# A change to a kernel

A Trainium2 kernel in raw Bass. Each change is traced through the code before it is run; then its result is given, and at the end why.

## The inputs

From the reference program:

~~~python
D_MODEL = 2048
BATCH = 1
SEQ = 256
DEPTH = 2
HEAD_DIM = 128
ATTN_WIDTH = D_MODEL // 2
N_Q_HEADS = ATTN_WIDTH // HEAD_DIM
N_KV_HEADS = max(1, N_Q_HEADS // 4)
GQA_GROUP = N_Q_HEADS // N_KV_HEADS
KV_WIDTH = N_KV_HEADS * HEAD_DIM
WINDOW = 128
BLOCK = 128
GMLP_WIDTH = D_MODEL - ATTN_WIDTH
GMLP_HEAD_DIM = 128
N_GMLP_HEADS = GMLP_WIDTH // GMLP_HEAD_DIM
CHUNK = 128
IN_WIDTH = ATTN_WIDTH + 2 * KV_WIDTH + 2 * GMLP_WIDTH
D_FF = 5632
CONV_WIDTH = 3
ROPE_THETA = 10000.0
EPS = 1e-6
MASK_VALUE = -1e30
DEPTH_2 = 1
CTX_LEN = 256
GRID_W = 64
N_MOD = 6
D_MIX = D_MODEL
HY_W = D_MIX // 2
HY_GROUPS = 8
HY_ORDER = 2
HY_PROJ = (HY_ORDER + 1) * HY_W
HY_CONV = 3
HY_POS_EMB = 33
HY_FILT_H = 64
HY_TARGET = 1e-2
HY_FAST = 0.3
HY_SLOW = 1.5
SSD_W = D_MIX - HY_W
SSD_HEADDIM = 64
SSD_HEADS = SSD_W // SSD_HEADDIM
SSD_GROUPS = 2
SSD_HPG = SSD_HEADS // SSD_GROUPS
SSD_STATE = 128
SSD_CONV = 3
SSD_CHUNK = 128
SSD_XBC = SSD_W + 2 * SSD_GROUPS * SSD_STATE
def setup_inputs(seed=0):
    out = dict(first_inputs(seed))
    for name, value in second_inputs(seed + 1).items():
        if name != "x":
            out[name + "_2"] = value
    return out
def setup_inputs(seed=0):
    import zlib
    import numpy as np
    out = dict(_drawn_inputs(seed))
    spreads = {}
    factors = {'norm1_g': 3.058,
     'q_norm_g': 8.0,
     'k_norm_g': 8.0,
     'sink': 8.0,
     'sgu_ln_g': 8.0,
     'sgu_ln_b': 8.0,
     'b_s': 7.067,
     'attn_out_g': 5.664,
     'sgu_out_g': 5.943,
     'norm2_g': 5.311,
     'conv_b': 8.0,
     'ctx_2': 6.403,
     'c_ctx_2': 8.0,
     'norm1_w_2': 11.172,
     'hy_conv_b_2': 37.171,
     'filt_freq_2': 2.672,
     'hy_norm_w_2': 56.856,
     'ssd_conv_b_2': 64.0,
     'ssd_d_2': 64.0,
     'ssd_norm_w_2': 56.0,
     'norm2_w_2': 11.215}
    for name, (base, spread) in spreads.items():
        noise = np.random.default_rng([zlib.crc32(name.encode()), seed]).standard_normal(out[name].shape)
        drawn = base * np.exp(spread * noise) if base else spread * noise
        out[name] = jnp.asarray(drawn.astype(out[name].dtype))
    for name, factor in factors.items():
        out[name] = (out[name] * factor).astype(out[name].dtype)
    return out
~~~

## The kernel

This version passes the check below. Parts that the changes do not touch are left out, as marked.

~~~python
import math
import numpy as np
D, TOK, TT, P = 2048, 256, 2, 128
KT = D // P
CH = 512
NS = 4
HD, NQ, NKV = 128, 8, 2
DFF = 5632
FT = DFF // P
NPAIR = DFF // CH
EPS = 1e-6
HYW = SSW = 1024
HY_EMB, HY_HID = 33, 64
NH, PH = 16, 64
# ... lines 15 to 46 left out
def program(nc, t, out):
# ... lines 48 to 63 left out
    raw, lo, hi, at_raw, at_hi = [], [], [], [], []
# ... lines 65 to 183 left out
    ctx_first = sbt("ctx_first", [P, TT, D], at=at_gv)
    ada_sum = [sbt("ada_sum0", [P, CH], at=at_sum0), sbt("ada_sum1", [P, CH], at=at_junk2)]
    cond_rows = sbt("cond_rows", [P, 2, P], at=at_sum0)
    ada_last = [sbt(f"ada_last{i}", [P, CH], at=at(60 + 2 * i)) for i in range(2)]
    ctx_sb = sbt("ctx_sb", [P, TT, D], at=at(88))
# ... lines 189 to 198 left out
    dtn = [sbt(f"dt_{n}", [P, 4, 32], at=at(54 + i / 2)) for i, n in enumerate(
        ("raw", "abs", "exp", "w", "w2", "series", "relu", "dt", "da", "cum", "wc"))]
# ... lines 201 to 220 left out
    g_rows = [sbt(f"g_rows{i}", [P, D], at=at(104)) for i in range(2)]
    g_diags = [sbt(f"g_diag{i}", [P, 4, P], at=(at_junk2, at_sum0)[i]) for i in range(2)]
    g_diag = g_diags[0]
    hid_h = sbt("hid_h", [P, KT, TOK], F32R, at(32))
    hid_l = sbt("hid_l", [P, KT, TOK], F32R, at(48))
    n2_f = sbt("n2_f", [P, KT, TOK], at=at(32))
    y2 = [sbt(f"y2_{i}", [P, TT, CH], at=at(88 + 4 * i)) for i in range(2)]
    res_t = [sbt(f"res_t{i}", [P, TT, CH], at=at(80 + 4 * i)) for i in range(2)]
    f_norm = sbt("f_norm", [P, D], at=at(64))
# ... lines 230 to 237 left out
    acc = [[ps(f"acc{p}{i}") for i in range(TT)] for p in range(2)]
# ... lines 239 to 248 stand in the diff
    x_in, ctx_loaded = [sem(f"x_in{c}") for c in range(4)], sem("ctx_loaded")
# ... lines 250 to 303 left out
    DN_KT = [8, 9, 0, 1, 2, 3, 4, 5, 6, 7, 10]
    ADA_LAYER, ADA_SINGLE, ADA_UP = 9, 2, 4
    ADA_BLOCK, ADA_GATE = 18, 20
# ... lines 307 to 352 left out
        count, last = {"in": (4, 7), "o": (16, 1), "dn": (DN, 4)}[stage]
# ... lines 354 to 383 left out
    DT = 3
    SHARED = 4
    FIRST = [0, 4, 8, 12] + [13 + 5 * c for c in range(8)]
    OUT0 = FIRST[-1] + 5
# ... lines 388 to 412 left out
    def ring(n, q=0):
        return n % NS, q * (MLP_L // NS) + (R2 + n // NS)
# ... lines 415 to 437 left out
    UNITS = numbered(order, UL + 2)
# ... lines 439 to 455 left out
    USES = {u: (p, counts[p] + i) for p in range(2) for i, u in enumerate(uses[p])}
    MLP_A = [counts[p] + len(uses[p]) for p in range(2)]
    side_uses = [[], []]
    for b in range(2):
        for s in range(8):
            side_uses[b] += [("h", s), ("dft", s)]
        side_uses[b] += (["cum"], ["dt"])[b] + [("state", d) for d in range(2)] + ([("ada", ADA_BLOCK), ("ada", ADA_BLOCK + 1)], [])[b] + ["CB"] + [("off", g, i) for g in range(2) for i in range(TT)]
# ... lines 463 to 470 left out
    w_in_b, w_out_b = t["w_in_2"][0], t["w_out_2"][0]
# ... lines 472 to 478 stand in the diff
        if n < 2:
# ... lines 480 to 492 left out
    block = block_guard.__enter__()
# ... lines 494 to 503 stand in the diff
        sp.dma_start(ident[:], t["ident"]).then_inc(ident_in, 16)
# ... lines 505 to 520 left out
        for l in range(2):
            def ada_load(a):
                piece(rows(w_ada2, a % 4 * CH, 4, (l * ADA_LAYER + a // 4) * CH), *place(ADA_AT[l, a]))
            for c, col in enumerate(IN_COLS):
                for what in IN_ORDER[c]:
                    n = int(what[1:])
                    if what[0] == "p":
                        piece(rows(w_in2, l * D + n * CH, 4, col), *product_place(l, "in", c, n))
# ... lines 529 to 544 left out
            for what in O_ORDER[0]:
                n = int(what[1:])
                if what[0] == "p":
                    c, k = O_SEQ[n]
                    piece(rows(w_o2, l * D + k * CH, 4, c * CH), *product_place(l, "o", 0, n))
                else:
                    ada_load(n)
            def load_pair(j, _, off, rb, i, q0, __):
                for what in UP_ORDER:
                    n = int(what[1:])
                    if what[0] == "p":
                        piece(rows(w_up2, l * D + n % 4 * CH, 4, j * CH + n // 4 * DFF), *up_place(off, rb, what))
# ... lines 557 to 586 left out
        def piece2(n, src):
            s, r = ring(n)
            piece(src, s, r)
        for k in range(2):
            piece2(k, rows(w_in_b, k * CH, 4, CHUNKS[0][0]))
# ... lines 592 to 594 left out
        def filter_load(s):
            o, ch = s // 4, slice(s % 4 * FC, (s % 4 + 1) * FC)
# ... lines 597 to 611 left out
        sp.wait_ge(sin_s, 2)
        filter_load(0)
# ... lines 614 to 622 stand in the diff
                if n < 2:
                    continue
                if s is None:
                    i, k = ADA2[n]
                    piece2(n, rows(w_ada2, k * CH, 4, i * CH))
                else:
                    piece2(n, rows(w_in_b, s * CH, 4, col))
                filter_moves(n)
        def out_piece(n):
            c, k = OUT[n]
            piece2(OUT0 + n, rows(w_out_b, k * CH, 4, c * CH))
# ... lines 634 to 640 stand in the diff
            for m in range(2):
                for q in range(4):
                    sp.dma_start(K[o][m][:, :, q * FC:(q + 1) * FC], k_store[4 * o + q, :, m]).then_inc(k_in[o], 16)
            if o == 0:
                sp.dma_start(idft[:], t["idft"]).then_inc(idft_in, 16)
        for n in range(2, 16):
# ... lines 647 to 649 left out
            if n == 8:
                sp.dma_start(f_norm[:], t["final_norm_w_2"].rearrange("(o n) -> o n", o=1).to_broadcast([P, D])).then_inc(fnorm_in, 16)
        with sp.Fori(0, 4) as q:
            r = sp.snap(q * (MLP_L // NS) + R2)
            for m, what in enumerate(MLP_ORDER):
                n = int(what[1:])
                c, k = n // NS % 4, n % NS
                if what[0] == "a":
                    src = rows(w_ada2, n * CH, 4, q * CH + ADA_GATE * CH)
                elif n < 16:
                    src = rows(w1_b, k * CH, 4, q * D + c * CH)
                else:
                    src = rows(w2_b, q * D + k * CH, 4, c * CH)
                piece(src, (MLP0 + m) % NS, r + (MLP0 + m) // NS)
# ... lines 664 to 669 left out
    def _(pool):
# ... lines 671 to 676 left out
        pool.sem_inc(one_s, 1)
# ... lines 678 to 692 left out
        root(22, x_rstd[:], x_ss[:], TT)
# ... lines 694 to 703 stand in the diff
                act_.wait_ge(t_full[b], k)
                for j in range(2):
                    kt = 2 * i + j
                    nc.scalar.activation(dst(kt), tb[b][:, j * TOK:(j + 1) * TOK], ACT.Copy,
                                         scale=table[:, col + kt:col + kt + 1]).then_inc(part_hi, 1)
        def chunk_hi(l, u0, c, col, dst):
            gained_hi(l, u0 + 2 * c, 4, col + 4 * c, lambda kt: dst(4 * c + kt))
        def layer_tables(l):
            act_.wait_ge(t_full[0], unit(l, U_TAB)[1])
            nc.scalar.activation(table[:, 0:T_CB], tb[0][:, 0:T_CB], ACT.Copy)
            nc.scalar.activation(table[:, T_CB:T_CW], tb[0][:, P:P + 88], ACT.Copy).then_inc(t_free[0], 1)
            act_.wait_ge(t_full[1], unit(l, U_TAB)[1])
            nc.scalar.activation(table[:, T_CW:].rearrange("p (k f) -> p k f", k=3),
                                 tb[1][:, 0:3 * P].rearrange("p (k f) -> p k f", k=3)[:, :, 0:88], ACT.Copy).then_inc(t_free[1], 1)
# ... lines 718 to 732 left out
        def whole_hi(names, full, dst, kt0):
            for i, u in enumerate(names):
                b, k = UNITS[u]
                act_.wait_ge(t_free[b], k + 1)
                two = slice(kt0 + 2 * i, kt0 + 2 * i + 2)
                nc.scalar.activation(dst[:, two], full[:, two], ACT.Copy).then_inc(part2_hi, 1)
# ... lines 739 to 752 left out
        def block_tables():
            for u, at_, n in (("tab", V_N1, V_CW), ("tab2", V_CW, 108)):
                b, k = UNITS[u]
                act_.wait_ge(t_full[b], k)
                nc.scalar.activation(table2[:, at_:at_ + n], tb[b][:, 0:n], ACT.Copy).then_inc(t_free[b], 1)
        act_.wait_ge(first_clear, 1)
        for r0, n, src in ((0, 16, t["c_2"][0]), (16, 16, t["c_ctx_2"])):
# ... lines 760 to 762 left out
        for dst, src in table_rows(0):
# ... lines 764 to 772 left out
        for l in range(2):
            def copy_turned(u, dst):
                b, k = unit(l, u)
                act_.wait_ge(t_full[b], k)
                nc.scalar.activation(dst, tb[b][:], ACT.Copy).then_inc(t_free[b], 1)
# ... lines 778 to 790 left out
            for c in range(7):
                for n in range(4):
# ... lines 793 to 809 left out
                    if (c, n) == (2, 2):
                        for i in range(TT):
                            b, k = unit(l, U_K + i)
                            act_.wait_ge(t_full[b], k)
                            nc.scalar.activation(heads(8, 2, i), tb[b][:, 0:256].rearrange("p (h q) -> p h q", h=2), ACT.Copy).then_inc(t_free[b], 1)
                    if (c, n) in ((3, 0), (4, 0)):
                        for i in range(TT):
                            b, k = unit(l, (U_QA, U_QB)[c - 3] + i)
                            act_.wait_ge(t_full[b], k)
                            nc.scalar.activation(heads(4 * (c - 3), 4, i), tb[b][:].rearrange("p (h q) -> p h q", h=4), ACT.Copy).then_inc(t_free[b], 1)
# ... lines 820 to 835 left out
                    if (c, n) == (6, 3):
# ... lines 837 to 843 stand in the diff
                    src, root = acc[p][i], x_rstd[:, i:i + 1]
                    if c == 0:
                        nc.scalar.activation(qk[:, i, 8:10].rearrange("p h d -> p (h d)"), src[:, 0:256], ACT.Copy, scale=root)
                        nc.scalar.activation(v_sb[:, i], src[:, 256:512], ACT.Copy, scale=root).then_inc(acc_free[p], 1)
                    elif c < 3:
                        nc.scalar.activation(qk[:, i, 4 * c - 4:4 * c].rearrange("p h d -> p (h d)"), src[:], ACT.Copy, scale=root).then_inc(acc_free[p], 1)
# ... lines 850 to 871 left out
            def centre(j, c):
                tk = l * (UL // 2) + j * 2 + (U_UP // 2 + 2 + c)
                for u in range(2):
# ... lines 875 to 877 left out
                    for f in range(2 * u, 2 * u + 2):
                        at = j * 4 + (44 * c + f)
# ... lines 880 to 886 stand in the diff
                tk = val(act_, l * (UL // 2) + j * 2 + (U_UP // 2 + 2))
                def split_up(n):
# ... lines 889 to 895 stand in the diff
                if before is None:
# ... lines 897 to 904 left out
                for k in range(TT):
                    nc.scalar.activation(y[0][:, k], acc[1 - l][k][:], ACT.Copy, scale=x_rstd[:, k:k + 1]).then_inc(acc_free[1 - l], 1)
# ... lines 907 to 915 left out
            def act_hi(i):
                ks = slice(4 * DN_KT[i], 4 * DN_KT[i] + 4)
                nc.scalar.activation(ah[:, ks], act[:, ks], ACT.Copy).then_inc(ah_s, 1)
# ... lines 919 to 945 left out
                        whole_hi([("ctx", 2 * (i - 6)), ("ctx", 2 * (i - 6) + 1)], hc_f, hc_h, 4 * (i - 6))
# ... lines 947 to 956 stand in the diff
            return a
# ... lines 958 to 967 left out
        def back2(n, s):
            for i in range(back_units((n, s))):
# ... lines 970 to 973 left out
                else:
                    nc.scalar.activation(conv_dest(n, s, i), tb[b][:], ACT.Silu if n < 3 else ACT.Copy).then_inc(t_free[b], 1)
        split_hi2(2)
        act_.wait_ge(rstd, 18)
        nc.scalar.activation(x_n[:, 0], x_sb[:, 0], ACT.Copy, scale=x_rstd[:, 0:1]).then_inc(xn_ready, 1)
        split_hi2(3)
        whole_features([("x", i) for i in range(8)], in_f, in_h)
        for j in range(12):
            for n, s in pieces_of(j):
                if n + 2 not in ADA2 and n + 2 >= NS:
                    split_hi2(n + 2)
                if s is None:
# ... lines 986 to 1007 left out
                if j == SHARED + 2 and s % 2 == 1:
                    for g in range(2):
                        act_.wait_ge(side_full[g], SIDE[g]["state", s // 2] + 1)
                        nc.scalar.activation(states[:, s // 2, g * CH:(g + 1) * CH], side[g][:], ACT.Copy).then_inc(side_free[g], 1)
            sl, r = ring(pieces_of(j)[-1][0])
            if j == DT:
                p, _ = USES["in", DT, "c"]
# ... lines 1015 to 1024 stand in the diff
                    if j >= SHARED + 6:
                        o = (j - SHARED - 6) * CH
                        a = nc.scalar.activation(zg[:, i, o:o + CH], acc[p][i][:], ACT.Silu)
                    else:
                        cols = 256 if (j, st_) == (2, "c") else CH
                        a = nc.scalar.activation(conv_buffers(j, st_)[0][:, i, 0:cols], acc[p][i][:, 0:cols], ACT.Copy)
# ... lines 1031 to 1041 left out
        def gate_diagonal(i):
            for f in range(4):
                a = nc.scalar.activation(g_diags[i % 2][:, f], ident[:], ACT.Copy, scale=mod[:, 32 + 4 * i + f, 0:1])
# ... lines 1045 to 1047 left out
        for i in range(4):
            b, k = UNITS["g", i]
            act_.wait_ge(t_full[b], k)
            nc.scalar.activation(g_rows[0][:, i * CH:(i + 1) * CH], tb[b][:], ACT.Copy).then_inc(t_free[b], 1)
# ... lines 1052 to 1058 left out
        for name, kt0, col in (("ssd", 8, V_SSD), ("hy", 0, V_HY)):
            if name == "hy":
                for n in (2, 3):
                    split_hi2(OUT0 + n)
            for i in range(4):
                b, k = UNITS[name, i]
                act_.wait_ge(t_full[b], k)
                for f in range(2):
                    kt = 2 * i + f
                    a = nc.scalar.activation(in_h[:, kt0 + kt], tb[b][:, f * TOK:(f + 1) * TOK], ACT.Copy, scale=table2[:, col + kt:col + kt + 1])
# ... lines 1069 to 1073 left out
        def scaled_chunk(c):
            for u in (2 * c, 2 * c + 1):
                b, k = UNITS["n2", u]
                act_.wait_ge(t_full[b], k)
                for f in range(2):
                    kt = 2 * u + f
                    a = nc.scalar.activation(n2_f[:, kt], tb[b][:, f * TOK:(f + 1) * TOK], ACT.Copy, scale=scale2[:, 2, kt:kt + 1])
                a.then_inc(t_free[b], 1)
        for n in range(16):
            if n >= 2:
                split_hi2(OUT0 + n + 2)
# ... lines 1085 to 1094 left out
        def hidden(q, last):
            kq = q * 4 if last else act_.snap(q * 4)
# ... lines 1097 to 1105 stand in the diff
                        if u == 0:
                            act_.wait_ge(hid_sq, kq + (c + 1))
                        nc.scalar.activation(hid_h[:, 4 * c + 2 * u:4 * c + 2 * u + 2].rearrange("p k n -> p (k n)"), y2[c % 2][:, u], ACT.Copy).then_inc(hid_hi, 1)
                if last and n >= 16 and n % NS == 3:
                    x_squares2(4 + (n - 16) // NS + 1, (n - 16) // NS)
                if n == MLP_DIAG:
                    act_.wait_ge(ada_mod, q + ADA_GATE)
                    for f in range(4):
                        kt = q * 4 + (4 * ADA_GATE + f)
                        a = nc.scalar.activation(g_diag[:, f], ident[:], ACT.Copy, scale=mod[:, ds(kt, 1), 0])
                    a.then_inc(gdiag_s, 1)
                if n == MLP_ROWS:
                    act_.wait_ge(gate_full, q + 1)
                    nc.scalar.activation(g_rows[1][:, ds(q * CH, CH)], side[1][:], ACT.Copy).then_inc(gate_rows, 1)
        with act_.Fori(0, 3) as q:
            hidden(q, False)
        hidden(3, True)
# ... lines 1123 to 1132 stand in the diff
                dve.wait_ge(part_hi, l * 48 + (h0 + 2 * i + 2))
                for j in range(2):
                    kt = 2 * i + j
                    last = nc.vector.scalar_tensor_tensor(
                        low(kt), tb[b][:, j * TOK:(j + 1) * TOK], table[:, col + kt:col + kt + 1],
                        high(kt).bitcast(F32), ALU.mult, ALU.subtract)
                last.then_inc(t_free[b], 1)
        def chunk_lo(l, u0, c, col, h0, low, high):
            gained_lo(l, u0 + 2 * c, 4, col + 4 * c, h0 + 4 * c, lambda kt: low(4 * c + kt), lambda kt: high(4 * c + kt))
        def normalise(sq):
# ... lines 1143 to 1145 left out
            nc.vector.tensor_scalar(x_ss[:], x_ss[:], 1.0 / D, EPS, ALU.mult, ALU.add).then_inc(stat, 1)
# ... lines 1147 to 1152 left out
                nc.vector.tensor_tensor(mod[:, ds(i * 4, 4), 0], side[0][:, 0:4], b_ada[:, ds(i * 4, 4)], ALU.add).then_inc(ada_mod, 1)
# ... lines 1154 to 1168 stand in the diff
        nc.vector.tensor_copy(b_ada[:], tb[1][:, 0:96]).then_inc(t_free[1], 1)
        dve.wait_ge(cond_s, 1)
        def whole(names, full, low, high, which, shift, kt0, done):
            def low_part(i):
                dve.wait_ge(part2_hi, done + i + 1)
                two = slice(kt0 + 2 * i, kt0 + 2 * i + 2)
                nc.vector.tensor_tensor(low[:, two], full[:, two], high[:, two].bitcast(F32), ALU.subtract).then_inc(part2_lo, 1)
# ... lines 1176 to 1186 left out
        def block_scales(which):
# ... lines 1188 to 1190 left out
            for m in which:
                kt, c, v = ((16, 0, V_N1), (16, 1, V_N1), (64, 0, V_N2))[m]
                nc.vector.scalar_tensor_tensor(scale2[:, m], mod[:, kt:kt + KT, c], 1.0, table2[:, v:v + KT], ALU.add, ALU.mult)
        def c_sums(dst, src, k0, n):
            for k in range(n):
                c = silu_c[:, 0, k0 + k:k0 + k + 1]
                if k0 + k == 0:
                    a = nc.vector.tensor_scalar(dst[:], src[:, k], c, None, ALU.mult)
                else:
                    a = nc.vector.scalar_tensor_tensor(dst[:], src[:, k], c, dst[:], ALU.mult, ALU.add)
                if k < n - 1:
                    dve.drain()
# ... lines 1203 to 1220 stand in the diff
            i, q = l * ADA_LAYER + a // 4, a % 4
            if (q, half) == (0, 0) and i > 0:
                modulate(i - 1, i - 1 < ADA_BOTH)
            ada_half(*place(ADA_AT[l, a]), q, half, 2 if i < ADA_BOTH else 1)
        def sine_argument(i):
# ... lines 1226 to 1236 left out
            nc.vector.tensor_scalar(hdn_n[:], hdn_n[:], 12582912.0, None, ALU.subtract)
# ... lines 1238 to 1242 left out
        for l in range(2):
# ... lines 1244 to 1408 left out
            for n in range(16):
# ... lines 1410 to 1419 left out
                if n in (2, 3):
                    k0 = 8 + 4 * (n - 2)
# ... lines 1422 to 1447 left out
            def up_pair(j, before, off, rb, i, q0, total):
                def split_up(n):
                    split_lo(*up_place(off, rb, f"p{n}"))
                def ada_up(m, half):
                    if total is not None and (m, half) == (0, 0):
                        modulate(total, l == 0)
                    ada_half(*up_place(off, rb, f"a{m}"), q0 + m, half, 2 - l)
                split_up(2)
                if before is None:
# ... lines 1457 to 1473 left out
            def act_lo(i):
                ks = slice(4 * DN_KT[i], 4 * DN_KT[i] + 4)
                dve.wait_ge(ah_s, l * DN + i + 1)
                nc.vector.tensor_tensor(al[:, ks], act[:, ks], ah[:, ks].bitcast(F32), ALU.subtract).then_inc(al_s, 1)
            act_lo(0)
            act_lo(1)
            for c in range(4):
                for i in range(DN):
# ... lines 1482 to 1492 left out
                    if (l, c, i) == (1, 1, DN - 1):
                        nc.vector.tensor_reduce(c_ss[:], c_parts[:], X_AXIS, ALU.add)
                        dve.drain()
                        nc.vector.tensor_scalar(c_ss[:], c_ss[:], 1.0 / D, EPS, ALU.mult, ALU.add).then_inc(stat, 1)
# ... lines 1497 to 1506 left out
            add_to_x(l, "dn", 3, DN - 1)
# ... lines 1508 to 1517 stand in the diff
            a.then_inc(diag_s, 1)
        def x_norm(sq, k):
# ... lines 1520 to 1523 left out
            nc.vector.tensor_scalar(x_ss[:], x_ss[:], 1.0 / D, EPS, ALU.mult, ALU.add).then_inc(stat, 1)
            dve.wait_ge(rstd, k)
        def taps2(n, s):
# ... lines 1527 to 1529 left out
            for u in range(tiles_of((n, s)) // 2):
                b, _ = UNITS["F", n, s, u]
# ... lines 1532 to 1581 left out
        def filter_taps(s):
# ... lines 1583 to 1592 left out
            nc.vector.tensor_tensor(flt_dif[:], flt_q[:], flt_h0[:], ALU.subtract)
# ... lines 1594 to 1599 left out
        def filter_spectrum(s):
# ... lines 1601 to 1613 left out
            nc.vector.tensor_tensor(flt_dif[:, 1], flt_h0[:, 1], flt_h0[:, 0], ALU.subtract)
            dve.drain()
            nc.vector.tensor_tensor(flt_sum[:, 0], flt_q[:, 0], flt_q[:, 1], ALU.add)
            nc.vector.tensor_tensor(flt_sum[:, 1], flt_q[:, 0], flt_q[:, 1], ALU.subtract)
# ... lines 1618 to 1623 left out
        for i in range(8):
# ... lines 1625 to 1627 left out
            two = slice(2 * i, 2 * i + 2)
            nc.vector.tensor_tensor(in_l[:, two], in_f[:, two], in_h[:, two].bitcast(F32), ALU.subtract).then_inc(part2_lo, 1)
        dve.sem_inc(mt_used, 2)
# ... lines 1631 to 1633 left out
        for j in range(12):
            for n, s in pieces_of(j):
# ... lines 1636 to 1645 stand in the diff
                if (j, s) == (SHARED, 1):
                    step_widths()
                if n > 0:
                    filter_step(n)
                if s is None:
                    continue
                if (j, s) == (SHARED + 4, 3):
                    last_modulation(ADA_BLOCK)
                if j in (1, 2) and s < 2:
# ... lines 1655 to 1661 stand in the diff
                    step_logs()
# ... lines 1663 to 1677 left out
        last_modulation(ADA_BLOCK + 1)
        block_scales((2,))
        LE, GT, ONES, LT, GE = range(5)
        for g in range(2):
            dve.wait_ge(side_full[g], SIDE[g]["CB"] + 1)
            for d, blocks in enumerate((((0, 0, LE), (0, 1, None), (1, 1, LE)), ((1, 0, None), (1, 1, GE), (0, 0, GE)))):
                for n, (si, li, m) in enumerate(blocks):
                    o = cbm[:, g, d, n * P:(n + 1) * P]
                    src = side[g][:, si * TOK + li * P:si * TOK + (li + 1) * P]
                    if m is None:
# ... lines 1688 to 1751 left out
        def convolved(z):
            o, c = z // 2, z % 2
            ch = slice(c * CH, (c + 1) * CH)
# ... lines 1755 to 1758 left out
        def mix_low(m):
            name, kt0, col = (("ssd", 8, V_SSD), ("hy", 0, V_HY))[m]
            for i in range(4):
                b, _ = UNITS[name, i]
                dve.wait_ge(part2_hi, 16 + 4 * m + i + 1)
                for f in range(2):
                    kt = 2 * i + f
                    a = nc.vector.scalar_tensor_tensor(in_l[:, kt0 + kt], tb[b][:, f * TOK:(f + 1) * TOK], table2[:, col + kt:col + kt + 1],
                                                       in_h[:, kt0 + kt].bitcast(F32), ALU.mult, ALU.subtract)
# ... lines 1768 to 1782 left out
        split_lo2(OUT0 + 2)
# ... lines 1784 to 1793 left out
        split_lo2(OUT0 + 3)
        mix_low(1)
        def gated_add(g, p, c, banks, free):
            ch = slice(c * CH, (c + 1) * CH)
# ... lines 1798 to 1802 left out
        for n in range(16):
            if n >= 2:
# ... lines 1805 to 1811 stand in the diff
        diagonal(x_rstd)
        def block_n2_low(i):
            dve.wait_ge(part2_hi, 24 + i + 1)
            for kt in (2 * i, 2 * i + 1):
                a = nc.vector.scalar_tensor_tensor(in_l[:, kt], n2_f[:, kt], mod[:, 48 + kt, 0:1], in_h[:, kt].bitcast(F32), ALU.add, ALU.subtract)
# ... lines 1817 to 1827 left out
        def hidden(q, last):
            hq = 8 * q if last else dve.snap(q * 8)
# ... lines 1830 to 1839 stand in the diff
                        dve.wait_ge(hid_hi, hq + (2 * c + u + 1))
                        two = slice(4 * c + 2 * u, 4 * c + 2 * u + 2)
                        nc.vector.tensor_tensor(hid_l[:, two].rearrange("p k n -> p (k n)"), y2[c % 2][:, u],
                                                hid_h[:, two].rearrange("p k n -> p (k n)").bitcast(F32), ALU.subtract).then_inc(hid_lo, 1)
# ... lines 1844 to 1850 stand in the diff
                            gated_add(1, p, c, banks, free)
# ... lines 1852 to 1866 left out
                if n in MLP_ADA:
                    k, h = MLP_ADA[n]
                    ada_half(*ring(mlp_at(f"a{k}"), q), k, h, 1)
# ... lines 1870 to 1873 left out
                if last and n in (17, 21, 25, 28):
                    c = (n - 17) // 4 if n < 28 else 3
                    ch = slice(c * CH, (c + 1) * CH)
# ... lines 1877 to 1888 left out
        for i in range(TT):
            for c in range(4):
                ch = slice(c * CH, (c + 1) * CH)
                nc.vector.scalar_tensor_tensor(x_sb[:, i, ch], x_sb[:, i, ch], x_rstd[:, i:i + 1], f_norm[:, ch], ALU.mult, ALU.mult).then_inc(final_s, 1)
    @block.tensor
    def _(pe):
# ... lines 1895 to 1909 stand in the diff
            n = 2 if both else 1
# ... lines 1911 to 1927 left out
        def turn2(u, blocks, to=None):
            b = fill(u)
            for i, src in enumerate(blocks):
                if to is None:
# ... lines 1932 to 1955 left out
        for l in range(2):
# ... lines 1957 to 2083 left out
            def up_pair(j, before, off, rb, i, q0, total):
# ... lines 2085 to 2087 left out
                for n in range(4):
                    if before is None:
                        chunk_ready(l, U_N2, n)
                    up_product(n)
                    if n == 0:
                        if before is None:
# ... lines 2094 to 2097 left out
                        if total is not None:
# ... lines 2099 to 2105 left out
            for c in range(4):
                p = take_acc("dn", c)
                for i in range(DN):
# ... lines 2109 to 2137 left out
                    if l == 1 and c == 3 and 6 <= i <= 9:
                        pe.wait_ge(ctx_n, 2)
                        for u in (2 * (i - 6), 2 * (i - 6) + 1):
# ... lines 2141 to 2152 stand in the diff
                            nc.tensor.matmul(o, h_[:, kt, tok], wh[:, k, 0:cols], start=(kt == first), stop=False)
                            nc.tensor.matmul(o, h_[:, kt, tok], wl[:, k, 0:cols], start=False, stop=False)
                            last = nc.tensor.matmul(o, l_[:, kt, tok], wh[:, k, 0:cols], start=False, stop=(kt == final))
                if frees:
                    last.then_inc(w_free[s][h], 1)
# ... lines 2158 to 2166 stand in the diff
                    own = banks[f][:, 0:TOK]
                    if kt < KT - 1:
                        nc.tensor.matmul(both, hi[s][:, k, cols], in_hl[:, :, kt], start=(kt == 0), stop=False)
                        last = nc.tensor.matmul(own, lo[s][:, k, cols], in_hl[:, 0, kt], start=False, stop=False)
# ... lines 2171 to 2191 stand in the diff
            for s in "xc":
                read(("in", DT, s))
            o = fill_side(1, "dt")
# ... lines 2195 to 2232 left out
        def running_sums():
            o = fill_side(0, "cum")
            pe.wait_ge(da_s, 1)
            for m in range(2):
                near = ((LE, GE), (GT, LT))[m]
                for i in range(TT):
                    for d in range(2):
                        at_ = 64 * m + 32 * i + NH * d
                        other = (i == 1) == ((m == 0) == (d == 0))
                        col = lambda k: dt_da[:, 2 * m + k, d * NH:(d + 1) * NH]
                        last = nc.tensor.matmul(o[:, at_:at_ + NH], masks[:, near[d]], col(i), start=True, stop=not other)
                        if other:
                            last = nc.tensor.matmul(o[:, at_:at_ + NH], masks[:, ONES], col(1 - i), start=False, stop=True)
# ... lines 2246 to 2252 left out
                last.then_inc(side_full[g], 1)
# ... lines 2254 to 2260 stand in the diff
        def filter_visit(slot):
# ... lines 2262 to 2284 left out
        for j in range(12):
            cols = CHUNKS[j][2]
            streams = [(acc[take(("in", j, "x"))], in_h, in_l, 32 if j == DT else CH)]
# ... lines 2288 to 2297 left out
            for n, s in pieces_of(j):
                if s is None:
# ... lines 2300 to 2302 left out
                if j == DT:
# ... lines 2304 to 2357 left out
        for g in range(2):
# ... lines 2359 to 2368 left out
            nc.tensor.sem_inc(y_done, 1)
# ... lines 2370 to 2510 left out
~~~

## The check

Each version is built for the chip and then run in the instruction-level simulator with its race detector on. The run must end, and the outputs must be finite and agree with the reference within bounds. A version can fail by a data race, a semaphore race, a deadlock, NaN or inf, wrong values, a read of memory that it has not written, or a refusal by the build. The simulator fills memory that was never written with NaN and refuses most reads of bytes that still belong to an earlier tile.

## Change 1, to the kernel above

~~~diff
--- before.py
+++ after.py
@@ -239,10 +239,10 @@
     tb = [ps(f"turn{i}") for i in range(2)]
     side = [ps("side0"), ps("side1")]
     sem = nc.alloc_semaphore
-    w_loaded = [[sem(f"w_loaded{s}_{h}") for h in range(2)] for s in range(NS)]
-    w_hi = [[sem(f"w_hi{s}_{h}") for h in range(2)] for s in range(NS)]
-    w_lo = [[sem(f"w_lo{s}_{h}") for h in range(2)] for s in range(NS)]
-    w_free = [[sem(f"w_free{s}_{h}") for h in range(2)] for s in range(NS)]
+    w_loaded = [[sem(f"w_loaded{s}_{k}") for k in range(4)] for s in range(NS)]
+    w_hi = [sem(f"w_hi{s}") for s in range(NS)]
+    w_lo = [sem(f"w_lo{s}") for s in range(NS)]
+    w_free = [[sem(f"w_free{s}_{k}") for k in range(4)] for s in range(NS)]
     acc_free = [sem(f"acc_free{p}") for p in range(2)]
     t_full = [sem(f"t_full{b}") for b in range(2)]
     t_free = [sem(f"t_free{b}") for b in range(2)]
@@ -472,7 +472,7 @@
     w1_b, w2_b = t["w_mlp1_2"][0], t["w_mlp2_2"][0]
     V_N1, V_N2, V_HY, V_SSD, V_CB, V_CW = 0, 16, 32, 40, 48, 84
     def dt_view(w, h):
-        return w[:, 2 * h, 0:256].rearrange("p (k n) -> p k n", n=32)
+        return w[:, h, 0:128].rearrange("p (k n) -> p k n", n=32)
     def conv_buffers(n, s):
         return (yB["xc".index(s)], cvB["xc".index(s)]) if n < 3 else (yC[n % 2], cvC[n % 2])
     def conv_dest(n, s, i):
@@ -494,10 +494,9 @@
     @block.sync
     def _(sp):
         def piece(src, s, r, n=4):
-            for h in range(2):
-                ks = slice(2 * h, min(2 * h + 2, n))
-                sp.wait_ge(w_free[s][h], r)
-                sp.dma_start(raw[s][:, ks], src[:, ks]).then_inc(w_loaded[s][h], 16)
+            for k in range(4):
+                sp.wait_ge(w_free[s][k], r)
+                sp.dma_start(raw[s][:, k], src[:, k]).then_inc(w_loaded[s][k], 16)
         x_rows = t["x"][0].rearrange("(t p) d -> p t d", p=P)
         def x_chunk(c):
             sp.dma_start(x_sb[:, :, c * CH:(c + 1) * CH], x_rows[:, :, c * CH:(c + 1) * CH]).then_inc(x_in[c], 16)
@@ -614,9 +613,9 @@
         for j, (col, _, _) in enumerate(CHUNKS):
             if j == DT:
                 s, r = ring(FIRST[j])
-                for h in range(2):
+                for h in range(4):
                     sp.wait_ge(w_free[s][h], r)
-                    sp.dma_start(dt_view(raw[s], h), w_in_b[h * D // 2:(h + 1) * D // 2, col:col + 32].rearrange("(k p) n -> p k n", p=P)).then_inc(w_loaded[s][h], 16)
+                    sp.dma_start(dt_view(raw[s], h), w_in_b[h * D // 4:(h + 1) * D // 4, col:col + 32].rearrange("(k p) n -> p k n", p=P)).then_inc(w_loaded[s][h], 16)
                 filter_moves(FIRST[j])
                 continue
             for n, s in pieces_of(j):
@@ -634,7 +633,7 @@
         for n in range(2):
             out_piece(n)
         for n in (2, 3):
-            for h in range(2):
+            for h in range(4):
                 sp.wait_ge(w_free[ring(OUT0 + n)[0]][h], ring(OUT0 + n)[1])
         sp.wait_ge(k_stored, 16 * 16)
         for o in range(2):
@@ -694,10 +693,9 @@
     @block.scalar
     def _(act_):
         def split_hi(s, r, n=4):
-            for h in range(2):
-                ks = slice(2 * h, min(2 * h + 2, n))
-                act_.wait_ge(w_loaded[s][h], r * 16)
-                nc.scalar.activation(hi[s][:, ks], raw[s][:, ks], ACT.Copy).then_inc(w_hi[s][h], 1)
+            for k in range(4):
+                act_.wait_ge(w_loaded[s][k], r * 16)
+                nc.scalar.activation(hi[s][:, k], raw[s][:, k], ACT.Copy).then_inc(w_hi[s], 1)
         def gained_hi(l, u0, n, col, dst):
             for i in range(n // 2):
                 b, k = unit(l, u0 + i)
@@ -837,7 +835,7 @@
                         gained_hi(l, U_AT, 4, T_AO, mix_high)
                 p, _ = ACC[l, "in", c]
                 sl, r = product_place(l, "in", c, 3)
-                act_.wait_ge(w_free[sl][1], r + 1)
+                act_.wait_ge(w_free[sl][3], r + 1)
                 if c == 0:
                     act_.wait_ge(rstd, l * 8 + 1)
                 for i in range(TT):
@@ -880,7 +878,7 @@
                         nc.scalar.activation(cv[c][:, f], tb[u][:, (f % 2) * TOK:(f % 2 + 1) * TOK], ACT.Identity,
                                              scale=table[:, ds(at + (T_CW + 88), 1)], bias=table[:, ds(at + T_CB, 1)]).then_inc(conv_id, 1)
             def gate_values(sl, r):
-                act_.wait_ge(w_free[sl][1], r + 1)
+                act_.wait_ge(w_free[sl][3], r + 1)
                 for k in range(TT):
                     nc.scalar.activation(y[1][:, k], acc[l][k][:], ACT.Copy, scale=x_rstd[:, k:k + 1]).then_inc(acc_free[l], 1)
             def up_pair(j, before, off, rb, i, q0, total):
@@ -889,7 +887,7 @@
                     split_hi(*up_place(off, rb, f"p{n}"))
                 def product_done(n):
                     sl, r = up_place(off, rb, f"p{n}")
-                    act_.wait_ge(w_free[sl][1], r + 1)
+                    act_.wait_ge(w_free[sl][3], r + 1)
                 if before is not None:
                     gate_values((off - 1) % NS, val(act_, rb + (off - 1) // NS))
                 split_up(2)
@@ -947,10 +945,10 @@
             x_squares(l, "dn", 3, junk_down[1])
         def split_hi2(n, q=0):
             s, r = ring(n, q)
-            for h in range(2):
+            for h in range(4):
                 act_.wait_ge(w_loaded[s][h], r * 16)
-                v = (lambda w: dt_view(w, h)) if n == FIRST[DT] else lambda w: w[:, 2 * h:2 * h + 2]
-                nc.scalar.activation(v(hi[s]), v(raw[s]), ACT.Copy).then_inc(w_hi[s][h], 1)
+                v = (lambda w: dt_view(w, h)) if n == FIRST[DT] else lambda w: w[:, h]
+                nc.scalar.activation(v(hi[s]), v(raw[s]), ACT.Copy).then_inc(w_hi[s], 1)
         def square_sum2(src, dst):
             a = nc.scalar.activation(junk2[:], src, ACT.Square, accum_out=dst)
             act_.drain()
@@ -1015,10 +1013,10 @@
                 act_.wait_ge(dt_ctx_s, 1)
                 nc.scalar.activation(dt_T[:, 1], acc[p][0][0:32, 0:TOK], ACT.Copy).then_inc(acc_free[p], 1)
                 p, _ = USES["in", DT, "x"]
-                act_.wait_ge(w_free[sl][1], r + 1)
+                act_.wait_ge(w_free[sl][3], r + 1)
                 nc.scalar.activation(dt_T[:, 0], acc[p][0][0:32, 0:TOK], ACT.Copy).then_inc(acc_free[p], 1)
                 continue
-            act_.wait_ge(w_free[sl][1], r + 1)
+            act_.wait_ge(w_free[sl][3], r + 1)
             for st_ in ("xc" if j < SHARED else "x"):
                 p, k = USES["in", j, st_]
                 for i in range(TT):
@@ -1097,9 +1095,9 @@
             for n in range(32):
                 if not (last and n >= 30):
                     s, r = ring(mlp_product(n + 2), q)
-                    for h in range(2):
-                        act_.wait_ge(w_loaded[s][h], r * 16)
-                        nc.scalar.activation(hi[s][:, 2 * h:2 * h + 2], raw[s][:, 2 * h:2 * h + 2], ACT.Copy).then_inc(w_hi[s][h], 1)
+                    for k in range(4):
+                        act_.wait_ge(w_loaded[s][k], r * 16)
+                        nc.scalar.activation(hi[s][:, k], raw[s][:, k], ACT.Copy).then_inc(w_hi[s], 1)
                 if n % NS == 1 and 1 <= n // NS <= 4:
                     c = n // NS - 1
                     for u in range(2):
@@ -1123,10 +1121,9 @@
     @block.vector
     def _(dve):
         def split_lo(s, r, n=4):
-            for h in range(2):
-                ks = slice(2 * h, min(2 * h + 2, n))
-                dve.wait_ge(w_hi[s][h], r)
-                nc.vector.tensor_tensor(lo[s][:, ks], raw[s][:, ks], hi[s][:, ks].bitcast(F32), ALU.subtract).then_inc(w_lo[s][h], 1)
+            for k in range(4):
+                dve.wait_ge(w_hi[s], r * 4 + (k - 3))
+                nc.vector.tensor_tensor(lo[s][:, k], raw[s][:, k], hi[s][:, k].bitcast(F32), ALU.subtract).then_inc(w_lo[s], 1)
         def gained_lo(l, u0, n, col, h0, low, high):
             for i in range(n // 2):
                 b, k = unit(l, u0 + i)
@@ -1154,15 +1151,15 @@
         def add_to_x(l, stage, c, n):
             p, _ = ACC[l, stage, c]
             s, r = product_place(l, stage, 0 if stage == "o" else c, n)
-            dve.wait_ge(w_free[s][1], r + 1)
+            dve.wait_ge(w_free[s][3], r + 1)
             for i in range(TT):
                 at = x_sb[:, i, ds(c * CH, CH)]
                 nc.vector.tensor_tensor(at, at, acc[p][i][:], ALU.add).then_inc(acc_free[p], 1)
         nc.vector.memset(cond_rows[:], 0.0).then_inc(first_clear, 1)
         nc.vector.memset(staged[:], 0.0).then_inc(staged_clear, 1)
         for s in range(NS):
-            for h in range(2):
-                dve.sem_inc(w_free[s][h], 1)
+            for k in range(4):
+                dve.sem_inc(w_free[s][k], 1)
         for s in (*acc_free, *t_free, act_s, ada_mod, gate_rows):
             dve.sem_inc(s, 1)
         dve.wait_ge(t_full[1], 1)
@@ -1203,18 +1200,18 @@
             return a
         def ada_half(s, r, q, half, vectors):
             for k in range(2 * half, 2 * half + 2):
-                dve.drain()
                 if k == 2 * half:
-                    dve.wait_ge(w_loaded[s][half], r * 16)
+                    dve.drain()
+                dve.wait_ge(w_loaded[s][k], r * 16)
                 for v in range(vectors):
                     c = silu_c[:, v, 4 * q + k:4 * q + k + 1]
                     if 4 * q + k == 0:
                         a = nc.vector.tensor_scalar(ada_sum[v][:], raw[s][:, k], c, None, ALU.mult)
                     else:
                         a = nc.vector.scalar_tensor_tensor(ada_sum[v][:], raw[s][:, k], c, ada_sum[v][:], ALU.mult, ALU.add)
-            a.then_inc(w_hi[s][half], 1)
-            dve.drain().then_inc(w_lo[s][half], 1)
-            dve.sem_inc(w_free[s][half], 1)
+                a.then_inc(w_hi[s], 1)
+                dve.drain().then_inc(w_lo[s], 1)
+                dve.sem_inc(w_free[s][k], 1)
             if (q, half) == (3, 1):
                 dve.sem_inc(ada_sums, 1)
         def ada(l, a, half):
@@ -1508,10 +1505,10 @@
         modulate(2 * ADA_LAYER - 1, False)
         def split_lo2(n):
             s, r = ring(n)
-            for h in range(2):
-                dve.wait_ge(w_hi[s][h], r)
-                v = (lambda w: dt_view(w, h)) if n == FIRST[DT] else lambda w: w[:, 2 * h:2 * h + 2]
-                nc.vector.tensor_tensor(v(lo[s]), v(raw[s]), v(hi[s]).bitcast(F32), ALU.subtract).then_inc(w_lo[s][h], 1)
+            for h in range(4):
+                dve.wait_ge(w_hi[s], r * 4 + (h - 3))
+                v = (lambda w: dt_view(w, h)) if n == FIRST[DT] else lambda w: w[:, h]
+                nc.vector.tensor_tensor(v(lo[s]), v(raw[s]), v(hi[s]).bitcast(F32), ALU.subtract).then_inc(w_lo[s], 1)
         def diagonal(r):
             for i in range(TT):
                 a = nc.vector.tensor_scalar(diag[:, i], ident[:], r[:, i:i + 1], None, ALU.mult)
@@ -1636,10 +1633,10 @@
                 if n + 2 in ADA2:
                     i, q = ADA2[n + 2]
                     sl, r = ring(n + 2)
-                    for h in range(2):
+                    for h in range(4):
                         dve.wait_ge(w_loaded[sl][h], r * 16)
-                        c_sums(ada_last[i - ADA_BLOCK], raw[sl][:, 2 * h:2 * h + 2], 4 * q + 2 * h, 2).then_inc(w_hi[sl][h], 1)
-                        dve.drain().then_inc(w_lo[sl][h], 1)
+                        c_sums(ada_last[i - ADA_BLOCK], raw[sl][:, h:h + 1], 4 * q + h, 1).then_inc(w_hi[sl], 1)
+                        dve.drain().then_inc(w_lo[sl], 1)
                         dve.sem_inc(w_free[sl][h], 1)
                 elif n + 2 >= NS:
                     split_lo2(n + 2)
@@ -1655,7 +1652,7 @@
                     taps2(j - 1, "xc"[s])
                 if j == DT:
                     sl, r = ring(FIRST[DT])
-                    dve.wait_ge(w_free[sl][1], r + 1)
+                    dve.wait_ge(w_free[sl][3], r + 1)
                 if j == SHARED and s < 2:
                     taps2(2, "xc"[s])
                 if (j, s) == (SHARED, 3):
@@ -1805,7 +1802,7 @@
                 split_lo2(OUT0 + n + 2)
             if n in OUT_LAST:
                 sl, r = ring(OUT0 + n)
-                dve.wait_ge(w_free[sl][1], r + 1)
+                dve.wait_ge(w_free[sl][3], r + 1)
                 c = OUT_LAST.index(n)
                 gated_add(0, c % 2, c, acc[c % 2], acc_free[c % 2])
         x_norm(56, 21)
@@ -1830,10 +1827,9 @@
             for n in range(32):
                 if not (last and n >= 30):
                     s, r = ring(mlp_product(n + 2), q)
-                    for h in range(2):
-                        ks = slice(2 * h, 2 * h + 2)
-                        dve.wait_ge(w_hi[s][h], r)
-                        nc.vector.tensor_tensor(lo[s][:, ks], raw[s][:, ks], hi[s][:, ks].bitcast(F32), ALU.subtract).then_inc(w_lo[s][h], 1)
+                    for k in range(4):
+                        dve.wait_ge(w_hi[s], r * 4 + (k - 3))
+                        nc.vector.tensor_tensor(lo[s][:, k], raw[s][:, k], hi[s][:, k].bitcast(F32), ALU.subtract).then_inc(w_lo[s], 1)
                 if n % NS == 1 and 1 <= n // NS <= 4:
                     c = n // NS - 1
                     for u in range(2):
@@ -1844,7 +1840,7 @@
                 if n % NS == 3:
                     c, p = n // NS % 4, n // NS % 2
                     sl, r = ring(mlp_product(n), q)
-                    dve.wait_ge(w_free[sl][1], r + 1)
+                    dve.wait_ge(w_free[sl][3], r + 1)
                     if n >= 16:
                         banks, free = sum_banks[SUM_AT[c]], sum_free[SUM_AT[c]]
                         if last:
@@ -1895,15 +1891,13 @@
         def product(p, s, r, high, low, k0, first, final):
             for k in range(4):
                 kt = k0 + k
-                if k % 2 == 0:
-                    pe.wait_ge(w_lo[s][k // 2], r)
+                pe.wait_ge(w_lo[s], r * 4 + (k - 3))
                 for i in range(TT):
                     tok = slice(i * P, (i + 1) * P)
                     nc.tensor.matmul(acc[p][i][:], high(kt)[:, tok], hi[s][:, k], start=(kt == first), stop=False)
                     nc.tensor.matmul(acc[p][i][:], high(kt)[:, tok], lo[s][:, k], start=False, stop=False)
                     last = nc.tensor.matmul(acc[p][i][:], low(kt)[:, tok], hi[s][:, k], start=False, stop=(kt == final))
-                if k % 2 == 1:
-                    last.then_inc(w_free[s][k // 2], 1)
+                last.then_inc(w_free[s][k], 1)
         def ada_total(i, both):
             pe.wait_ge(ada_mod, i + 1)
             pe.wait_ge(ada_sums, i + 1)
@@ -2141,12 +2135,12 @@
                             turn2(("ctx", u), [ctx_sb[:, j, kt * P:(kt + 1) * P] for kt in (2 * u, 2 * u + 1) for j in range(TT)])
         def product2(n, k0, streams, q=0, first=0, final=KT - 1, frees=True):
             s, r = ring(n, q)
-            for h in range(2):
-                pe.wait_ge(w_lo[s][h], r)
-                wh, wl = hi[s][:, 2 * h:2 * h + 2], lo[s][:, 2 * h:2 * h + 2]
+            for h in range(4):
+                pe.wait_ge(w_lo[s], r * 4 + (h - 3))
+                wh, wl = hi[s][:, h:h + 1], lo[s][:, h:h + 1]
                 for banks, h_, l_, cols in streams:
-                    for k in range(2):
-                        kt = k0 + 2 * h + k
+                    for k in range(1):
+                        kt = k0 + h
                         for i in range(TT):
                             tok = slice(i * P, (i + 1) * P)
                             o = banks[i][:, 0:cols]
@@ -2158,9 +2152,8 @@
         def product_features(n, k0, banks, q):
             s, r = ring(n, q)
             for k in range(4):
-                kt, h = k0 + k, k // 2
-                if k % 2 == 0:
-                    pe.wait_ge(w_lo[s][h], r)
+                kt = k0 + k
+                pe.wait_ge(w_lo[s], r * 4 + (k - 3))
                 for f in range(4):
                     cols = slice(f * P, (f + 1) * P)
                     both = banks[f][:].rearrange("p (a n) -> p a n", a=2)
@@ -2171,21 +2164,20 @@
                     else:
                         nc.tensor.matmul(own, lo[s][:, k, cols], in_hl[:, 0, kt], start=False, stop=False)
                         last = nc.tensor.matmul(both, hi[s][:, k, cols], in_hl[:, :, kt], start=False, stop=True)
-                if k % 2 == 1:
-                    last.then_inc(w_free[s][h], 1)
+                last.then_inc(w_free[s][k], 1)
         def product_dt(n, streams):
             s, r = ring(n)
-            for h in range(2):
-                pe.wait_ge(w_lo[s][h], r)
+            for h in range(4):
+                pe.wait_ge(w_lo[s], r * 4 + (h - 3))
                 wh, wl = dt_view(hi[s], h), dt_view(lo[s], h)
                 for banks, h_, l_, done in streams:
                     o = banks[0][0:32, 0:TOK]
-                    for k in range(KT // 2):
-                        kt = KT // 2 * h + k
+                    for k in range(KT // 4):
+                        kt = KT // 4 * h + k
                         nc.tensor.matmul(o, wh[:, k], h_[:, kt], start=(kt == 0), stop=False)
                         nc.tensor.matmul(o, wl[:, k], h_[:, kt], start=False, stop=False)
                         last = nc.tensor.matmul(o, wh[:, k], l_[:, kt], start=False, stop=(kt == KT - 1))
-                    if done is not None and h == 1:
+                    if done is not None and h == 3:
                         last.then_inc(done, 1)
                 last.then_inc(w_free[s][h], 1)
         def turn_dt():
@@ -2254,7 +2246,7 @@
         def last_total(i):
             sl, r = ring(max(n for n in ADA2 if ADA2[n][0] == i))
             o = fill_side(0, ("ada", i))
-            pe.wait_ge(w_free[sl][1], r + 1)
+            pe.wait_ge(w_free[sl][3], r + 1)
             for f in range(4):
                 last = nc.tensor.matmul(o[:, f:f + 1], ada_last[i - ADA_BLOCK][:, f * P:(f + 1) * P], one[:], start=True, stop=True)
             last.then_inc(side_full[0], 1)
~~~

### Trace

1. Hunks in order.
- Semaphores: `w_loaded` and `w_free` go from 2 halves to 4 slices per slot. `w_hi` and `w_lo` become one per slot.
- `dt_view` takes slice h, columns 0:128, as 4 blocks of 32.
- SP: `piece` issues 4 DMAs, the dt piece 4 quarter loads. The wait before the `K` loads covers 4 slices.
- ACT: `split_hi`, `split_hi2` and the MLP split work per slice. Waits on `w_free[..][1]` become `[3]` (five places).
- DVE: `split_lo`, `split_lo2` and the MLP split wait `r * 4 + (k - 3)`. The initial `sem_inc` covers 4 slices, `ada_half` signals per slice, and the `ADA2` path calls `c_sums` with n=1. `[1]` becomes `[3]` in four places.
- PE: `product`, `product2`, `product_features`, `product_dt` and `last_total` are re-indexed.

2. Semaphore number. Before: 4 arrays of 8 = 32. After: 16+4+4+16 = 40, so 8 more out of a core's 256. Several allocation lines are left out, so the total cannot be formed.

3. Threshold arithmetic. `wait_ge(w_loaded[s][k], r * 16)` puts the first round at r=1. Slices 0..3 then wait for w_hi 1,2,3,4. Round 2 gives 5..8, and round 50 gives 197..200. Each round must add exactly four. `split_hi` adds four, two `ada_half` calls add two each, the `ADA2` loop adds four, and dt adds four. `w_lo` gets four per round in the same cases. The formula holds as long as every use of a slot is one of these, as every printed one is.

4. `w_free` starts at 1, and slice k gets one more per round: from PE for products, from DVE for ada. Round r waits r and round r+1 waits r+1. The `r + 1` waits on `[3]` stand for the last slice of a product. The Trainium skill's TensorE page says matmuls start and complete in program order, so completion of slice 3 covers slices 0 to 2 and the accumulator can be read.

5. Does a single `w_lo` let PE through early? Only DVE increments it, by `split_lo`, `split_lo2`, the MLP split or `dve.drain().then_inc(w_lo[s], 1)`. DVE is strict FIFO, so the increment that brings 4r+k-3 belongs to slice k of round r. Before that, DVE has waited for `w_hi` of the same slice, so `hi` is ready too.

6. `w_hi` is harder, because ACT increments it for products and DVE for ada. Let round r-1 be ada and round r a product. After ada slice 0, `dve.sem_inc(w_free[s][k], 1)` lets SP load slice 0 of round r, and ACT may increment `w_hi[s]` before DVE has done slices 1 to 3. Formerly each half had its own semaphore, and ACT's increment followed DVE's through `w_free`. Now these increments of one semaphore are unordered against each other. Can a wait be met wrongly?

7. The only printed waits on `w_hi` are on DVE itself. Example r=2: ada adds four on DVE, then `split_lo` waits for 5. Every ada increment stands ahead in DVE's own stream, each followed by `dve.drain()`. When the wait for 5 is reached, four are present, whether ACT's slice 0 came third or fifth. Value 5 then requires one ACT increment, and ACT's first of this round is slice 0. Value 6 requires slice 1, and so on up to 8. No interleaving makes the wait true without the right ACT slice.

8. Could `split_lo` of round r stand between the two halves of ada round r-1 in DVE's order? The old `w_hi[s][1]` wait for r would then have hung, so the order cannot be such. In the opposite case (product then ada), DVE has passed all four waits of the product round before its ada instructions, so no ACT increment is outstanding. Round r+1 cannot run ahead on slice 0 of a product: its `w_free` comes from PE after `w_lo` of slice 0, and ACT's increments are in stream order, so the counts still map to slices.

9. A detector that wants all increments of one semaphore ordered among themselves would still object to step 6. The set that each wait counts is fixed, so this is a remaining risk and not a shown fault.

10. Drains in `ada_half`. The accumulation reads `ada_sum[v]` written by the previous k. Old code drained at the top of each k. The new one drains at the top of each half and after each k through `dve.drain().then_inc(w_lo[s], 1)`. Between k=0 and k=1 that trailing drain stands, and the two v values use different tiles. The same-engine read after write, of which the Trainium skill's VectorE page warns, is covered. `sem_inc(w_free)` follows the drain, so `raw` is read before reload.

11. `c_sums(..., raw[sl][:, h:h + 1], 4 * q + h, 1)`: src[:, 0] is slice h, and the coefficient index 4q+h covers 0..15 over q=0..3. Only index 0 starts with `tensor_scalar`. The inner drain vanishes for n=1, but the outer drain follows each h.

12. dt piece. Rows h*512 to (h+1)*512 rearrange to 4 blocks of 32 columns = 128, and `dt_view` writes those in slice h. ACT, DVE and PE use the same view. PE runs k=0..3 with kt=4h+k: h=0 gives 0..3, h=3 gives 12..15. start at 0, stop at 15. `done` fires at h=3, and x completion is seen by `w_free[sl][3]`. Columns 128:512 are neither written nor read.

13. `product2`: h=0..3, kt=k0+h, `wh` one slice wide and indexed 0. With k0=12 the last kt is 15 = the default `final`. Each stream keeps start and stop at its own first and last kt, so no accumulation group is restarted. Slice h is freed after the last stream. `product_features` and `product` free every k after all their matmuls.

14. Buffer reuse. The chain for slice k is w_free, DMA, w_loaded, ACT `hi`, w_hi, DVE `lo`, w_lo, PE, w_free. ACT's write of `hi[s][:, k]` for the next round follows PE's release of exactly k. DVE's `lo` write follows ACT. Nothing crosses into another slice.

15. Deadlock: SP's slice waits are no stronger than the half waits. Slice 0 no longer needs slice 1 free. ACT, DVE and PE keep the order of their pieces, with finer waits, so no new cycle arises.

16. `piece` ignores n now, but the printed calls all pass views of four. In the `Fori` loops, r is a register value, and `r * 4 + (k - 3)` is at least 1 in the end. Products such as `r * 16` already stood in waits. Left-out lines might hold an old index. They cannot be judged.

17. Weighing: counts, drains, views and releases close. The riskiest new sharing is `w_hi[s]`, incremented by ACT and DVE in no fixed mutual order. It is closed by `dve.wait_ge(w_hi[s], r * 4 + (k - 3))` being on the engine that made all the ada increments earlier. The forecast is a pass, with a semaphore race report as the chief alternative.

Verdict before the run: it passes the check (chance of passing: 69 in 100).

### Result

The version passed the check. It also gave the right result on a Trainium2 chip.

## Why change 1 passed

A near version failed with a semaphore race:

~~~text
SemaphoreRace: DVE (I-14160) increments semaphore 124:w_free0 from 448 to 449 and is not ordered after SP (I-3422)'s wait for it >= 446, which can be met by PE (I-24736) (incremented it to 446) and also by this update: on hardware the wait may pass after either.
~~~

From that version to this one (the hunks that bear on the fault; 13 others are left out):

~~~diff
--- before.py
+++ after.py
@@ -243,5 +243,5 @@
     w_hi = [sem(f"w_hi{s}") for s in range(NS)]
     w_lo = [sem(f"w_lo{s}") for s in range(NS)]
-    w_free = [sem(f"w_free{s}") for s in range(NS)]
+    w_free = [[sem(f"w_free{s}_{k}") for k in range(4)] for s in range(NS)]
     acc_free = [sem(f"acc_free{p}") for p in range(2)]
     t_full = [sem(f"t_full{b}") for b in range(2)]
@@ -496,5 +496,5 @@
         def piece(src, s, r, n=4):
             for k in range(4):
-                sp.wait_ge(w_free[s], r * 4 + (k - 3))
+                sp.wait_ge(w_free[s][k], r)
                 sp.dma_start(raw[s][:, k], src[:, k]).then_inc(w_loaded[s][k], 16)
         x_rows = t["x"][0].rearrange("(t p) d -> p t d", p=P)
@@ -888,5 +888,5 @@
                 def product_done(n):
                     sl, r = up_place(off, rb, f"p{n}")
-                    act_.wait_ge(w_free[sl], r * 4 + 4)
+                    act_.wait_ge(w_free[sl][3], r + 1)
                 if before is not None:
                     gate_values((off - 1) % NS, val(act_, rb + (off - 1) // NS))
@@ -1212,5 +1212,5 @@
                 a.then_inc(w_hi[s], 1)
                 dve.drain().then_inc(w_lo[s], 1)
-                dve.sem_inc(w_free[s], 1)
+                dve.sem_inc(w_free[s][k], 1)
             if (q, half) == (3, 1):
                 dve.sem_inc(ada_sums, 1)
@@ -1638,5 +1638,5 @@
                         c_sums(ada_last[i - ADA_BLOCK], raw[sl][:, h:h + 1], 4 * q + h, 1).then_inc(w_hi[sl], 1)
                         dve.drain().then_inc(w_lo[sl], 1)
-                        dve.sem_inc(w_free[sl], 1)
+                        dve.sem_inc(w_free[sl][h], 1)
                 elif n + 2 >= NS:
                     split_lo2(n + 2)
@@ -1898,5 +1898,5 @@
                     nc.tensor.matmul(acc[p][i][:], high(kt)[:, tok], lo[s][:, k], start=False, stop=False)
                     last = nc.tensor.matmul(acc[p][i][:], low(kt)[:, tok], hi[s][:, k], start=False, stop=(kt == final))
-                last.then_inc(w_free[s], 1)
+                last.then_inc(w_free[s][k], 1)
         def ada_total(i, both):
             pe.wait_ge(ada_mod, i + 1)
@@ -2149,5 +2149,5 @@
                             last = nc.tensor.matmul(o, l_[:, kt, tok], wh[:, k, 0:cols], start=False, stop=(kt == final))
                 if frees:
-                    last.then_inc(w_free[s], 1)
+                    last.then_inc(w_free[s][h], 1)
         def product_features(n, k0, banks, q):
             s, r = ring(n, q)
~~~

The riskiest place is the release of a slot when an ada piece, released by DVE, follows a product, released by PE.

The near version had one `w_free[s]`. The message's wait for 446 is `r * 4 + (k - 3)` with r = 112, k = 1: SP waits for PE to release slice 1 of round 111. Rounds 1 to 111 plus the four initial increments make 448, so DVE's 448 to 449 is slice 0 of round 112, likely from `ada_half` or the `ADA2` loop. That increment needs only slice 0 loaded, which follows SP's wait for 445, not its wait for 446. With PE still at 445, DVE's increment could supply 446. A wait such as `r * 4 + 4` for a finished product could likewise pass early if DVE's next increment were not ordered after it or after the increments it counts.

Here the increment is `dve.sem_inc(w_free[s][k], 1)`, behind `dve.wait_ge(w_loaded[s][k], r * 16)`. That load is issued only after `sp.wait_ge(w_free[s][k], r)`, so PE's release of the same slice comes first and DVE's next increment cannot stand in for it.

A shared `w_hi[s]` holds because its printed waits are on DVE, behind DVE's own increments. All printed `w_lo[s]` increments are DVE's. The deciding rule, that no other increment may meet a wait, comes from the message.

The trace in hindsight. The forecast was right. Step 7 decided the shared `w_hi`, and the pass settles the checker doubt in step 9.

The `w_free` risk was only half closed. Step 4 names both producers, and step 14 traces a chain through PE alone. Neither asks whether DVE's ada increment can meet a wait meant for PE; the slice's own load closes that.

Step 4 is false in "stand for the last slice of a product": in `last_total`, `pe.wait_ge(w_free[sl][3], r + 1)` takes `sl` from `ADA2` and waits for DVE's release of an ada piece.

Steps 2 and 16 left the semaphore total and unseen indices open; the build and run passed with them.

To carry over. When per-slice semaphores are merged or split and two engines release the same slot, check for each wait whether the other engine's next increment is ordered after it or after the increments it counts. A load of the same slice, issued after that wait and awaited before the increment, orders the two.
